# A change to a kernel

A Trainium2 kernel in Tile. Each change is traced through the code before it is run; then its result is given, and at the end why.

## The inputs

From the reference program:

~~~python
D_MODEL = 1024
BATCH = 1
SEQ = 256
DEPTH = 2
DEC_BATCH = 8
DEC_SEQ = 8
PAST_LEN = 2048
PAGE_SIZE = 128
MIX = D_MODEL
G_A = MIX // 4
G_B = MIX // 4
G_C = MIX // 4
G_D = MIX // 4
N_MIXERS = 4
HEAD_DIM = 64
A_HEADS = G_A // HEAD_DIM
CHUNK = 128
POOL_WINDOWS = (2, 4, 8, 16)
POOL_GROUPS = len(POOL_WINDOWS)
POOL_GDIM = G_B // POOL_GROUPS
POOL_BUF = max(POOL_WINDOWS) - 1
SCONV_W = 3
DCONV_W = 31
D_FF = 128 * ((8 * D_MODEL // 3 + 127) // 128)
N_ADA = 9
ALPHA = (2 * DEPTH) ** 0.25
BETA = (8 * DEPTH) ** -0.25
SPLIT_SIZES = (G_A, G_A, G_B, G_C, G_C, G_C, G_D, G_D)
IN_COLS = sum(SPLIT_SIZES)
SPLIT_POINTS = tuple(int(s) for s in np.cumsum(SPLIT_SIZES)[:-1])
kernel_name = "hymba_style_conv_pool_sgu_decoder_step"
_first_inputs = setup_inputs
_narrow_inputs = setup_inputs
~~~

The reference program's inputs, by name, type and shape:

~~~text
x_prompt: float32 [1, 256, 1024]
x_sample: float32 [8, 8, 1024]
state_pool: float32 [2, 8, 15, 256]
state_sconv: float32 [2, 8, 2, 256]
state_dconv: float32 [2, 8, 30, 256]
c_prompt: float32 [1, 1024]
c_sample: float32 [8, 1024]
ln_in_g: float32 [1024]
ln_in_b: float32 [1024]
w_ada: float32 [2, 1024, 9216]
b_ada: float32 [2, 9216]
ffn1_w_gate: float32 [2, 1024, 2816]
ffn1_w_up: float32 [2, 1024, 2816]
ffn1_w_down: float32 [2, 2816, 1024]
w_in: float32 [2, 1024, 2048]
sgu_ln_g: float32 [2, 256]
sgu_ln_b: float32 [2, 256]
sgu_w: float32 [2, 4, 128, 128]
sgu_b: float32 [2, 4, 128]
pool_w: float32 [2, 4, 64, 64]
pool_scale: float32 [2, 256]
sconv_w: float32 [2, 3, 256]
dconv_w: float32 [2, 31, 256]
dconv_b: float32 [2, 256]
conv_ln_g: float32 [2, 256]
conv_ln_b: float32 [2, 256]
out_norm_g: float32 [2, 1024]
w_out: float32 [2, 1024, 1024]
ffn2_w_gate: float32 [2, 1024, 2816]
ffn2_w_up: float32 [2, 1024, 2816]
ffn2_w_down: float32 [2, 2816, 1024]
post_ln_g: float32 [2, 3, 1024]
post_ln_b: float32 [2, 3, 1024]
~~~

## The kernel

This version passes the check below. Parts that the changes do not touch are left out, as marked.

~~~python
import numpy as np
import concourse.bass as bass
import concourse.tile as tile
from concourse import mybir
F32 = mybir.dt.float32
F32R = mybir.dt.float32r
AF = mybir.ActivationFunctionType
ALU = mybir.AluOpType
PSUM = bass.MemoryType.PSUM
P = 128
DM = 1024
NK = DM // P
L = 2
DFF = 2816
NF = DFF // P
NP_ = 256
NB = 8
NT_S = 8
NS = NB * NT_S
N = NP_ + NS
ALPHA = float((2 * L) ** 0.25)
EPS = 1e-5
EPS_RMS = 1e-6
POOL_BUF = 15
WIN = (2, 4, 8, 16)
TOKB = ((0, 128), (128, 256), (192, 320))
UP = 44
DN = 22
U_FFN1 = 0
U_DN1 = UP
U_IN = UP + DN
U_OUT = U_IN + 16
U_FFN2 = U_OUT + 8
U_DN2 = U_FFN2 + UP
U_LAYER = U_DN2 + DN
RAW_BUFS = 6
SPLIT_BUFS = 6
LOOKAHEAD = 4
CH = 5
AHEAD = (2, 2, 4, 4, 7, 8, 10)
START = "aawaawaawaa"
FIRST = (4, 6, 7)
Z_PRE = (5, 6, 7, 7)
Z_POST = (5, 6, 6, 8)
ADA_LN = (4, 4, 4, 4, 4)
ADA_FFN = (12, 4, 8, 0)
ADA_IN = (8, 4)
ADA_OUT = (4, 4)
RUN = 2
LN_ADA = (3, 2, 3)
PRESUB = 3
WO_ORDER = (0, 1, 3, 2, 6, 5, 4, 7)
WO_GROUPS = (2, 1, 3, 0)
TAIL_SPLIT = (1, (0, 0, 0, 0, 2, 1, 0, 0))
MIX_SEQ = """
    pool0 hc0 xb1 up0 val vstat up1 gc0 gb0 vnorm cconv0 gc1 hc1 gb1 mean cconv1 sub sq4 ada6 ctaps0 ctaps1 cgate0
    cgate1 stat4 pow4 vgain ada2 sq2 bc4 norm swish stat2 sq3 sgu pow2 pool1 ada2 stat3 bc2 pow3 poolmm mul2 hi2
    sq1 sgate bc3 lo2 sq0 ada2 stat1 mul3 hi3 pow1 ko0 stat0 lo3 pow0 bc1 mul1 ko1 hi1 lo1 step step bc0 mul0 hi0
    ada18 ko2 lo0 ko3 ko4 ko5
""".split()
MIX_OPS = [(w.rstrip("0123456789"), int("0" + w.lstrip("abcdefghijklmnopqrstuvwxyz"))) for w in MIX_SEQ]
PE_UNIT, PE_ADA, DVE_SPLIT, DVE_TAP = 3.3, 0.99, 1.15, 0.465
DVE_COST = {"pool": 3.5, "vstat": 1.3, "vnorm": 0.1, "cconv": 0.5, "ctaps": 1.2, "cgate": 0.4, "vgain": 2.0, "sgate": 1.0,
            "mul": 0.9, "lo": 0.8, "sub": 0.8, "norm": 0.8}
def _pcols():
    cols, n = {}, 0
    def add(name, w):
        nonlocal n
        cols[name] = (n, n + w)
        n += w
    add("ln_in_g", 8)
    add("ln_in_b", 8)
    for l in range(L):
        for i in range(3):
            add(f"pg{l}{i}", 8)
            add(f"pb{l}{i}", 8)
    for l in range(L):
        add(f"b_ada{l}", 72)
        add(f"ong{l}", 8)
        add(f"psc{l}", 2)
        add(f"dcb{l}", 2)
        add(f"clg{l}", 2)
        add(f"clb{l}", 2)
        add(f"scw{l}", 6)
        add(f"dcw{l}", 62)
    return cols, n
PC, PN = _pcols()
PLN = PC["b_ada0"][0]
PCHALF = PC["b_ada1"][0]
def ada_parts():
    order = [(0, part, q, 2) for q in (0, 2, 4, 6) for part in (0, 1)]
    for l in range(L):
        for part in range(9):
            if l == 0 and part < 2:
                continue
            order.append((l, part, 0, 8))
    return order
ADA = ada_parts()
ADA_PIECES = []
for _i, _p in enumerate(ADA):
    _n = _p[3] // 2
    ADA_PIECES += [(_i, _j, _n) for _j in range(_n)]
def ada_schedule():
    at = {0: 8}
    def spread(lo, hi, n):
        runs = n // RUN
        assert n == runs * RUN
        for i in range(runs):
            u = lo + (i * (hi - lo)) // runs
            at[u] = at.get(u, 0) + RUN
    for l in range(L):
        b = l * U_LAYER
        for i, u in enumerate((0, U_IN, U_FFN2)):
            if l or i:
                at[b + u] = ADA_LN[3 * l + i - 1]
        spread(b + 8, b + 62, ADA_FFN[2 * l])
        spread(b + U_IN + 6, b + U_OUT, ADA_IN[l])
        at[b + U_OUT] = ADA_OUT[l]
        spread(b + U_FFN2 + 8, b + U_LAYER - 6, ADA_FFN[2 * l + 1])
    assert sum(at.values()) == len(ADA_PIECES), (sum(at.values()), len(ADA_PIECES))
    return at
def ahead(u):
    return AHEAD[u] if u < len(AHEAD) else u + LOOKAHEAD + 1
class Stream:
    def __init__(self, kk):
        self.kk = kk
        self.total = L * U_LAYER
        self.at = ada_schedule()
        items, nsplit, na = [], 0, 0
        for c in START:
            if c == "a":
                items.append(("a", na))
                na += 1
            else:
                items.append(("w", nsplit // 2))
                nsplit += 2
        for u in range(self.total):
            for _ in range(self.at.get(u, 0) if u else 0):
                items.append(("a", na))
                na += 1
            while nsplit < min(ahead(u), self.total):
                if nsplit % 2 == 0:
                    items.append(("w", nsplit // 2))
                nsplit += 1
        self.items = items
        self.index = {it: i for i, it in enumerate(items)}
        self.left = [2 if it[0] == "w" else 1 for it in items]
        self.tiles = {}
        self.issued = 0
        self.u = -1
        self.pos = 8
        self.nsplit = 0
        self.ada_next = 0
        self.budget = 0
        self.keep = 0
        self.hold = False
        self.defer = False
        self.cur = None
        self.units = {}
        self.abg = []
        self.hook = None
    def pump(self):
        kk = self.kk
        while self.issued < len(self.items):
            i = self.issued
            if i >= RAW_BUFS and self.left[i - RAW_BUFS] > 0:
                break
            kind, n = self.items[i]
            t = kk.raw.tile([P, 2048], F32, tag="raw", name=f"raw{i}")
            src = kk.io["w_main"][n] if kind == "w" else kk.io["w_ada"][n]
            kk.nc.sync.dma_start(t, src)
            self.tiles[i] = t
            self.issued += 1
    def get(self, it):
        return self.tiles[self.index[it]]
    def done(self, it):
        i = self.index[it]
        self.left[i] -= 1
        if self.left[i] == 0:
            del self.tiles[i]
        self.pump()
    def split_hi(self, n):
        kk, out = self.kk, []
        while self.nsplit < min(n, self.total):
            s = self.nsplit
            it = ("w", s // 2)
            if self.index[it] not in self.tiles:
                break
            raw = self.get(it)[:, (s % 2) * 1024:(s % 2) * 1024 + 1024]
            hi = kk.sp.tile([P, 1024], F32R, tag="whi", name=f"whi{s}")
            lo = kk.sp.tile([P, 1024], F32R, tag="wlo", name=f"wlo{s}")
            kk.nc.scalar.copy(hi, raw)
            self.units[s] = (hi, lo)
            out.append((it, raw, hi, lo))
            self.nsplit += 1
        return out
    def split_lo(self, todo):
        for it, raw, hi, lo in todo:
            self.kk.nc.vector.tensor_tensor(lo, raw, hi, op=ALU.subtract)
            self.done(it)
    def split_until(self, n):
        while self.nsplit < min(n, self.total):
            todo = self.split_hi(self.nsplit + 1)
            assert todo
            self.split_lo(todo)
    def open_budget(self, u=None):
        self.budget += 2 * self.at.pop(self.u + 1 if u is None else u, 0)
    def ada(self, n):
        for _ in range(min(n, self.budget)):
            self.kk.ada_mm(self.ada_next)
            self.ada_next += 1
            self.budget -= 1
    def next_unit(self):
        kk = self.kk
        if not self.defer:
            kk.ada_adv(3)
        self.open_budget()
        nada = max(self.budget - self.keep, 0)
        self.ada(nada)
        kk.ada_adv(1)
        self.u += 1
        todo = [] if self.hold else self.split_hi(ahead(self.u))
        if self.hook:
            self.hook(self.u % U_LAYER - U_IN, nada / 2)
        self.split_lo(todo)
        assert self.nsplit > self.u
        for _ in range(min(2, len(self.abg))):
            self.abg.pop(0)()
        self.cur = self.units.pop(self.u)
        self.pos = 0
    def flush_abg(self, n):
        for _ in range(min(n, len(self.abg))):
            self.abg.pop(0)()
    def tile(self, n=1):
        if self.pos == 8:
            self.next_unit()
        assert self.pos + n <= 8
        hi, lo = self.cur
        a, b = self.pos * P, (self.pos + n) * P
        self.pos += n
        return hi[:, a:b], lo[:, a:b]
def sam(ap):
    return ap.rearrange("p (b t) -> p b t", t=NT_S)
class Kern:
    def __init__(self, tc, io, pools):
        self.tc = tc
        self.nc = tc.nc
        self.io = io
        self.raw, self.sp, self.c, self.t, self.ps = pools
        self.pend = []
        self.ada_done = set()
        self.tight = False
        self.st = Stream(self)
    def T(self, name, dt=F32):
        return self.big.tile([P, N], dt, tag="h", name=name)
    def mm(self, name, w=N):
        return self.ps.tile([P, w], F32, tag="mm", bufs=6, name=name)
    def rn(self, name):
        return self.ps.tile([P, 332], F32, tag="rn", bufs=2, name=name)
    def pc(self, name):
        a, b = PC[name]
        return self.par[:, a:b]
    def cbc(self, ap, n):
        return ap.unsqueeze(2).to_broadcast(list(ap.shape) + [n])
    def setup(self):
        nc, io = self.nc, self.io
        c = self.c
        xt = [self.sp.tile([P, DM], F32, tag="wlo", name=f"xt{b}") for b in range(3)]
# ... lines 269 to 271 left out
        self.cs = c.tile([P, NK, 32], F32, name="cs")
        self.par = c.tile([P, PN], F32, name="par")
        self.ident = c.tile([P, P], F32, name="ident")
        self.sel = c.tile([P, 54], F32, name="sel")
        nc.scalar.dma_start(self.cs, io["cT"])
        nc.scalar.dma_start(self.par, io["par"])
        nc.scalar.dma_start(self.ident, io["ident"])
        nc.scalar.dma_start(self.sel, io["sel"])
        self.st.pump()
        nc.scalar.activation(self.cs, self.cs, AF.Silu)
        self.o1024 = c.tile([P, P], F32, name="o1024")
        nc.vector.memset(self.o1024, 1.0 / 1024)
        self.k1024 = self.o1024[:, 0:1]
        self.o256 = c.tile([P, P], F32, name="o256")
        nc.vector.memset(self.o256, 1.0 / 256)
        self.mhalf = c.tile([P, 3], F32, name="mhalf")
        nc.vector.memset(self.mhalf, -0.5)
        for l in range(L):
            a0 = PC[f"b_ada{l}"][0]
            v = self.par[:, a0:a0 + 72].rearrange("p (i s k) -> p i s k", s=3, k=8)[:, :, 1:3, :]
            nc.vector.tensor_scalar(v, v, 1.0, None, op0=ALU.add)
        self.ada_sb = [c.tile([P, 72, 9], F32, name=f"ada{l}") for l in range(L)]
        mv = c.tile([P, 3, 2], F32, name="mvx")
        rs = c.tile([P, 6], F32, name="rsx")
        nc.vector.memset(mv, 1.0)
        for b in range(3):
            n = P if b < 2 else NS
            bs = self.t.tile([P, 2, 6], F32, tag="bsx", bufs=2, name=f"bsx{b}")
            for h in range(2):
                nc.vector.bn_stats(bs[:n, h, :], xt[b][:n, h * 512:(h + 1) * 512])
            nc.vector.bn_aggr(mv[:n, b, :], bs[:n])
        nc.vector.tensor_scalar(rs[:, 0:3], mv[:, :, 1], EPS, None, op0=ALU.add)
        nc.gpsimd.tensor_tensor(rs[:, 3:6], rs[:, 0:3], self.mhalf, op=ALU.pow)
        for b in range(3):
            n = P if b < 2 else NS
            nc.vector.tensor_scalar(xt[b][:n], xt[b][:n], mv[:n, b, 0:1], rs[:n, 3 + b:4 + b],
                                    op0=ALU.subtract, op1=ALU.mult)
        st = self.st
        st.open_budget(0)
        st.keep = 999
        zs = []
        pts = {}
        def turn(k):
            pt = pts[k] = self.mm(f"xtp{k}", 332)
            for b in range(3):
                n = P if b < 2 else NS
                nc.tensor.transpose(pt[:, b * P:b * P + n], xt[b][:n, k * P:(k + 1) * P], self.ident[:n, :n])
        def land(k):
            z = c.tile([P, N], F32, tag="res", bufs=8, name=f"x{k}")
            if k % 2:
                nc.scalar.copy(z, pts.pop(k)[:, 0:N])
            else:
                nc.vector.tensor_copy(z, pts.pop(k)[:, 0:N])
            zs.append(z)
        st.ada(2)
        self.ada_adv(1)
        st.ada(2)
        turn(0)
        turn(1)
        todo = st.split_hi(1)
        self.ada_adv(2)
        land(0)
        land(1)
        self.ada_adv(3)
        for k in range(2, 6):
            turn(k)
        return zs, todo, turn, land
    def setup2(self):
        nc, c = self.nc, self.c
        self.apar = c.tile([P, PLN], F32, name="apar")
        nc.vector.tensor_scalar(self.apar, self.par[:, :PLN], ALPHA, None, op0=ALU.mult)
        pm = self.rn("bmean")
        nc.tensor.matmul(pm[:, 0:PLN], self.o1024, self.apar, start=True, stop=True)
        t = c.tile([P, PLN], F32, name="bm")
        nc.vector.tensor_copy(t, pm[:, 0:PLN])
        v = t.rearrange("p (g k) -> p g k", k=8)
        for h in (4, 2, 1):
            nc.vector.tensor_tensor(v[:, :, 0:h], v[:, :, 0:h], v[:, :, h:2 * h], op=ALU.add)
        w = self.apar.rearrange("p (g two k) -> p g two k", two=2, k=8)[:, :, 1, :]
        m = t.rearrange("p (g two k) -> p g two k", two=2, k=8)[:, :, 1, 0]
        nc.vector.tensor_tensor(w, w, self.cbc(m, 8), op=ALU.subtract)
    def layer_consts(self, l):
        nc, io, c = self.nc, self.io, self.c
        self.wsT = c.tile([P, 4, P], F32, tag="wsT", name=f"wsT{l}")
        nc.sync.dma_start(self.wsT, io["wsT"][:, l])
        self.wsS = c.tile([P, 4, 64], F32, tag="wsS", name=f"wsS{l}")
        nc.sync.dma_start(self.wsS, io["wsS"][:, l])
        self.pw = c.tile([P, 2, P], F32, tag="pw", name=f"pw{l}")
        nc.sync.dma_start(self.pw, io["pw"][:, l])
        self.sgln = c.tile([P, 2, 256], F32, tag="sgln", name=f"sgln{l}")
        nc.sync.dma_start(self.sgln, io["sgln"][:, l])
        self.sgb = c.tile([P, 2, P], F32, tag="sgb", name=f"sgb{l}")
        nc.sync.dma_start(self.sgb, io["sgb"][:, l])
        if l == 0:
            self.inv = c.tile([P, 2, 17], F32, name="inv")
            nc.sync.dma_start(self.inv, io["inv"])
        nc.gpsimd.affine_select(self.wsT, self.wsT, pattern=[[0, 4], [1, P]], compare_op=ALU.is_ge,
                                fill=0.0, base=0, channel_multiplier=-1)
        nc.gpsimd.affine_select(self.wsS, self.wsS, pattern=[[0, 4], [8, 8], [1, 8]], compare_op=ALU.is_ge,
                                fill=0.0, base=64, channel_multiplier=-1)
    def ada_mm(self, h):
        nc = self.nc
        n, h = h // 2, h % 2
        i, j, npc = ADA_PIECES[n]
        nm = ADA[i][3]
        kn = NK // npc
        wt = self.st.get(("a", n)).rearrange("p (k c) -> p k c", k=kn)
        if (j, h) == (0, 0):
            if self.tight:
                self.ada_adv(3)
            self.ada_ps = self.rn(f"adp{n}") if nm == 2 else self.mm(f"adp{n}", 328)
        ps = self.ada_ps
        if nm == 2:
            for q in (2 * h, 2 * h + 1):
                for g in range(4):
                    k = g // 2 * 4 + q
                    nc.tensor.matmul(ps[32 * g:32 * g + 32, 0:P], self.cs[:, k, :],
                                     wt[:, k, g % 2 * P:g % 2 * P + P], start=(q == 0), stop=(q == 3))
        else:
            w, k = nm * 32, kn * j + h
            for g in range(4):
                nc.tensor.matmul(ps[32 * g:32 * g + 32, 0:w], self.cs[:, k, :], wt[:, h, g * w:(g + 1) * w],
                                 start=(k == 0), stop=(k == NK - 1))
        if h:
            self.st.done(("a", n))
            if j == npc - 1:
                self.pend.append([i, ps, None, 0])
    def ada_adv(self, stage, frm=0):
        nc = self.nc
        for e in self.pend:
            n, ps, ev, s = e
            l, part, m0, nm = ADA[n]
            ng = 2 if nm == 2 else 4
            w, nj, ne = nm // ng * P, nm // ng, 9 * ng
            sel = self.sel[:, 0:36] if ng == 4 else self.sel[:, 36:54]
            if s < frm:
                continue
            if s < 1 <= stage:
                ev = self.t.tile([P, 256], F32, tag="adev", bufs=2, name=f"adev{n}")
                nc.scalar.copy(ev[:, 0:w], ps[:, 0:w])
                e[2], e[3] = ev, 1
            if e[3] < 2 <= stage:
                for j in range(nj):
                    nc.tensor.matmul(ps[:, 256 + ne * j:256 + ne * j + ne], ev[:, j * P:(j + 1) * P], sel,
                                     start=True, stop=True)
                e[3] = 2
            if e[3] < 3 <= stage:
                m = part * 8 + m0
                a0 = PC[f"b_ada{l}"][0] + m
                o = self.ada_sb[l][:, m:m + nm, :].rearrange("p (g j) e -> p j g e", j=nj)
                b = self.par[:, a0:a0 + nm].rearrange("p (g j) -> p j g", j=nj)
                s_ = ps[:, 256:256 + ne * nj].rearrange("p (j g e) -> p j g e", j=nj, e=9)
                nc.vector.tensor_tensor(o, s_, b.unsqueeze(3).to_broadcast([P, nj, ng, 9]), op=ALU.add)
                e[3] = 3
                self.ada_done.add((l, part, m0))
        self.pend = [e for e in self.pend if e[3] < 3]
    def ada_step(self):
        for st in (3, 2, 1):
            self.ada_adv(st, st - 1)
    def modpars(self, l, i, gname, bname, ks):
        nc = self.nc
        k0, k1 = ks
        n = k1 - k0
        ada = self.ada_sb[l]
        assert all((l, 3 * i + p, k0 if (l, i) == (0, 0) else 0) in self.ada_done for p in (0, 1))
        if k0 == 0:
            self.A = self.t.tile([P, NK, 9], F32, tag="modA", bufs=2, name=f"A{l}{i}")
            self.B = self.t.tile([P, NK, 9], F32, tag="modB", bufs=2, name=f"B{l}{i}")
        s1 = self.t.tile([P, NK, 9], F32, tag="mods", bufs=1, name=f"s{l}{i}{k0}")
        sc = ada[:, (3 * i + 1) * 8 + k0:(3 * i + 1) * 8 + k1, :]
        sh = ada[:, 3 * i * 8 + k0:3 * i * 8 + k1, :]
        g = self.cbc(self.pc(gname)[:, k0:k1], 9)
        b = self.cbc(self.pc(bname)[:, k0:k1], 9)
        nc.vector.tensor_tensor(self.A[:, k0:k1], sc, g, op=ALU.mult)
        nc.vector.tensor_tensor(s1[:, :n], sc, b, op=ALU.mult)
        nc.vector.tensor_tensor(self.B[:, k0:k1], s1[:, :n], sh, op=ALU.add)
    def gate(self, l, i, half):
        assert (l, 3 * i + 2, 0) in self.ada_done
        src = self.ada_sb[l][:, (3 * i + 2) * 8:(3 * i + 3) * 8, :]
        if not half:
            return src
        G = self.t.tile([P, NK, 9], F32, tag="G", bufs=1, name=f"G{l}{i}")
        self.nc.vector.tensor_scalar(G, src, 0.5, None, op0=ALU.mult)
        return G
    def stat(self, S, col, srcs, w):
        n = len(srcs)
        for j, (a, b) in enumerate(TOKB):
            for i, src in enumerate(srcs):
                self.nc.tensor.matmul(S[:, col + j:col + j + 1], src[:, a:b], w, start=(i == 0), stop=(i == n - 1))
    def acc_init(self, nm):
        self.nm = nm
        self.qlast = None
        self.accS = self.t.tile([P, N], F32, tag="accS", bufs=1, name="S" + nm)
        self.accQ = self.t.tile([P, N], F32, tag="accQ", bufs=1, name="Q" + nm)
    def square(self, src, nm):
        q = self.t.tile([P, N], F32, tag="sq", bufs=2, name="sq" + nm)
        self.nc.scalar.activation(q, src, AF.Square)
        return q
    def acc_add(self, m, d):
        if m == 0:
            self.d0 = d
            self.nc.scalar.activation(self.accQ, d, AF.Square)
            return
        self.flush_q()
        self.qlast = (self.d0 if m == 1 else self.accS, d, self.square(d, f"{self.nm}{m}"))
    def flush_q(self):
        if self.qlast is not None:
            s, d, q = self.qlast
            self.nc.vector.tensor_tensor(self.accS, s, d, op=ALU.add)
            self.nc.vector.tensor_tensor(self.accQ, self.accQ, q, op=ALU.add)
            self.qlast = None
    def ln_finish(self, zs, ahead_=PRESUB):
        nc, st, nm = self.nc, self.st, self.nm
        V = nc.vector.tensor_tensor
        dl = zs[NK - 1]
        st.open_budget()
        n = ahead(st.u)
        def split(k):
            st.split_lo(st.split_hi(min(st.nsplit + k, n)))
        q7 = self.square(dl, nm + "7")
        V(self.accS, self.accS, dl, op=ALU.add)
        V(self.accQ, self.accQ, q7, op=ALU.add)
        todo = st.split_hi(min(st.nsplit + 1, n))
        rt, nt = self.rn("rb" + nm), self.rn("nb" + nm)
        v = self.t.tile([P, 9], F32, tag="lnv", bufs=2, name="v" + nm)
        S, Q = nt[:, 320:323], rt[:, 320:323]
        st.ada(LN_ADA[0])
        self.stat(S, 0, [self.accS], self.k1024)
        nc.vector.tensor_copy(v[:, 0:3], S)
        V(v[:, 6:9], v[:, 0:3], v[:, 0:3], op=ALU.mult)
        self.stat(Q, 0, [self.accQ], self.k1024)
        V(v[:, 3:6], Q, v[:, 6:9], op=ALU.subtract)
        nc.vector.tensor_scalar(v[:, 3:6], v[:, 3:6], 0.0, EPS, op0=ALU.max, op1=ALU.add)
        r = self.t.tile([P, 3], F32, tag="lnr", bufs=2, name="r" + nm)
        nc.gpsimd.tensor_tensor(r[:, 0:3], v[:, 3:6], self.mhalf, op=ALU.pow)
        self.bcast(v[:, 0:3], nt)
        for k in range(ahead_):
            V(zs[k], zs[k], nt[:, 0:N], op=ALU.subtract)
        st.split_lo(todo)
        st.ada(LN_ADA[1])
        self.bcast(r[:, 0:3], rt)
        self.ada_adv(1)
        split(1)
        self.ada_adv(2)
        st.ada(LN_ADA[2])
        return rt[:, 0:N], nt[:, 0:N]
    def bcast(self, r, ps):
        for j, (o, a, b) in enumerate(((0, 0, 128), (128, 0, 128), (256, 64, 128))):
            self.nc.tensor.matmul(ps[:, o:o + b - a], r[:, j:j + 1].to_broadcast([P, P]), self.ident[:, a:b],
                                  start=True, stop=True)
    def z_begin(self, zs, rb, mb, nm):
        self.zs, self.rb_, self.mb_, self.zn = zs, rb, mb, nm
        self.xhi, self.xlo = [], []
    def z_pair(self, k0, lead=False):
        nc = self.nc
        ks = (k0, k0 + 1)
        V = nc.vector.tensor_tensor
        xs, his, los = {}, {}, []
        groups = [(k0,), (k0 + 1,)] if lead else [ks]
        for k in ks:
            xs[k] = self.c.tile([P, N], F32, tag="xf", bufs=3, name=f"xf{self.zn}{k}")
            his[k] = self.c.tile([P, N], F32R, tag="xhi", bufs=8, name=f"xhi{self.zn}{k}")
        for grp in groups:
            if self.rb_ is not None:
                for k in grp:
                    if k >= PRESUB:
                        V(self.zs[k], self.zs[k], self.mb_, op=ALU.subtract)
                for k in grp:
                    V(self.zs[k], self.zs[k], self.rb_, op=ALU.mult)
            for k in grp:
                V(sam(xs[k][:, NP_:N]), sam(self.zs[k][:, NP_:N]), self.cbc(self.A[:, k, 1:9], NT_S), op=ALU.mult)
            for k in grp:
                V(sam(xs[k][:, NP_:N]), sam(xs[k][:, NP_:N]), self.cbc(self.B[:, k, 1:9], NT_S), op=ALU.add)
            first = lead and grp[0] == k0
            for k in grp:
                for o in (his, xs) if first else (xs,):
                    nc.scalar.activation(o[k][:, 0:NP_], self.zs[k][:, 0:NP_], AF.Identity,
                                         scale=self.A[:, k, 0:1], bias=self.B[:, k, 0:1])
                    if first and o is his:
                        nc.scalar.copy(his[k][:, NP_:N], xs[k][:, NP_:N])
            if not first:
                for k in grp:
                    nc.scalar.copy(his[k], xs[k])
        for k in ks:
            lo = self.c.tile([P, N], F32R, tag="xlo", bufs=8, name=f"xlo{self.zn}{k}")
            self.xhi.append(his[k])
            self.xlo.append(lo)
            los.append((lo, xs[k], his[k]))
        return los
    def z_lo(self, los):
        for lo, x, hi in los:
            self.nc.vector.tensor_tensor(lo, x, hi, op=ALU.subtract)
    def residual(self, gname, bname):
        for k in range(NK):
            z = self.zs[k]
            g0, b0 = PC[gname][0] + k, PC[bname][0] + k
            self.st.abg.append(lambda z=z, g0=g0, b0=b0: self.nc.scalar.activation(
                z, z, AF.Identity, scale=self.apar[:, g0:g0 + 1], bias=self.apar[:, b0:b0 + 1]))
        return self.zs
    def acc3(self, ps, w, x, first, last):
        (hi, lo), (xh, xl) = w, x
        mm = self.nc.tensor.matmul
        mm(ps, hi, xh, start=first, stop=False)
        mm(ps, hi, xl, start=False, stop=False)
        mm(ps, lo, xh, start=False, stop=last)
    def kouter(self, x, banks, first, last, mid=None):
        mm = self.nc.tensor.matmul
        ws = [self.st.tile() for _ in banks]
        xh, xl = x
        for w, b in zip(ws, banks):
            mm(b, w[0], xh, start=first, stop=False)
            mm(b, w[1], xh, start=False, stop=False)
        if mid:
            mid()
        for w, b in zip(ws, banks):
            mm(b, w[0], xl, start=False, stop=last)
    def xk(self, k):
        return self.xhi[k], self.xlo[k]
    def zchunk(self, nm, n, mid=None):
        st = self.st
        self.z_lo(self.z_pair(0, lead=True))
        self.ada_adv(1)
        banks = [self.mm(f"zc{nm}{i}") for i in range(n)]
        st.defer = st.hold = True
        u0 = st.u + 1
        for k in range(0, NK, 2):
            todo = st.split_hi(u0 + Z_PRE[k // 2])
            if k + 2 < NK:
                los = self.z_pair(k + 2)
                st.split_lo(todo)
                self.z_lo(los)
            else:
                st.split_lo(todo)
            st.split_until(u0 + Z_POST[k // 2])
            self.kouter(self.xk(k), banks, k == 0, False)
            if k == 2:
                st.defer = False
                self.ada_adv(3)
            if k == 4 and mid:
                mid()
            self.kouter(self.xk(k + 1), banks, False, k + 2 == NK)
        st.hold = False
        return banks
    def zchunk0(self, nm, gb, todo, turn, land):
        st = self.st
        def quarter(q):
            self.modpars(0, 0, gb[0], gb[1], (2 * q, 2 * q + 2))
            self.z_lo(self.z_pair(2 * q, lead=True))
        st.defer = True
        self.modpars(0, 0, gb[0], gb[1], (0, 2))
        los = self.z_pair(0, lead=True)
        st.split_lo(todo)
        self.z_lo(los)
        for k in range(2, 6):
            land(k)
        st.split_until(2)
        banks = [self.mm(f"zc{nm}{i}") for i in range(CH)]
        def piece():
            st.ada(2)
            self.ada_adv(1)
        for q in range(4):
            if q < 3:
                piece()
            self.kouter(self.xk(2 * q), banks, q == 0, False, piece if q < 3 else None)
            if q < 3:
                self.ada_adv(3)
                quarter(q + 1)
            self.kouter(self.xk(2 * q + 1), banks, False, q == 3)
            if q < 2:
                turn(6 + q)
                land(6 + q)
            if q < 3:
                st.split_until(FIRST[q])
        st.defer = False
        st.keep = 0
        return banks
    def proj(self, p):
        for k in range(NK):
            self.acc3(p, self.st.tile(), self.xk(k), k == 0, k == NK - 1)
        return p
    def ffn(self, nm, G, gb, mid, late, first):
        nc, st = self.nc, self.st
        hs = []
        with self.tc.tile_pool(name="h" + nm, bufs=2 * NF) as self.big:
            return self.ffn_body(nm, G, gb, mid, late, first, hs)
    def ffn_body(self, nm, G, gb, mid, late, first, hs):
        nc, st = self.nc, self.st
        def glu(m, pg, pu):
            sg = self.t.tile([P, N], F32, tag="sg", bufs=2, name=f"sg{nm}{m}")
            nc.scalar.activation(sg, pg, AF.Silu)
            nc.vector.tensor_tensor(sg, sg, pu, op=ALU.mult)
            hi = self.T(f"hh{nm}{m}", F32R)
            lo = self.T(f"hl{nm}{m}", F32R)
            nc.scalar.copy(hi, sg)
            nc.vector.tensor_tensor(lo, sg, hi, op=ALU.subtract)
            hs.append((hi, lo))
        if first:
            b = self.zchunk0(nm, gb, *first)
            self.setup2()
        else:
            b = self.zchunk(nm, CH)
        glu(0, b[0], b[1])
        glu(1, b[2], b[3])
        xs = self.residual(*gb)
        for m in range(2, NF):
# ... lines 677 to 683 left out
        for m in range(NK):
# ... lines 685 to 690 left out
            for k in range(NF):
                if m == NK - 1 and k == NF // 2:
                    late()
                self.acc3(po, st.tile(), hs[k], k == 0, k == NF - 1)
# ... lines 695 to 701 left out
    def evac(self, po, G, d, m):
        nc = self.nc
        t = self.t.tile([P, N], F32, tag="sg", bufs=2, name=f"evs{self.nm}{m}")
# ... lines 705 to 715 left out
    def rms_sq(self, nm, ys):
        out = []
        for j in range(2):
            q = self.mp.tile([P, N], F32, tag="rsq", bufs=4, name=f"sqrm{nm}{j}")
            self.nc.scalar.activation(q, ys[j], AF.Square)
            out.append(q)
        return out
    def rms_mul(self, l, grp, ys, rb):
        ong = self.pc(f"ong{l}")
        for j in range(2):
            kk = grp * 2 + j
            self.nc.vector.scalar_tensor_tensor(ys[j], ys[j], ong[:, kk:kk + 1], rb[:, 0:N], op0=ALU.mult, op1=ALU.mult)
    def rms_hi(self, l, grp, ys):
        res = []
        for j in range(2):
            if self.win_left:
                hi = self.mp.tile([P, N], F32R, tag="mhi", bufs=4, name=f"mh{l}{grp}{j}")
                lo = self.mp.tile([P, N], F32R, tag="mlo", bufs=4, name=f"ml{l}{grp}{j}")
            else:
                hi = self.c.tile([P, N], F32R, tag="xhi", bufs=8, name=f"mh{l}{grp}{j}")
                lo = self.c.tile([P, N], F32R, tag="xlo", bufs=8, name=f"ml{l}{grp}{j}")
            self.nc.scalar.copy(hi, ys[j])
            res.append((hi, lo))
        return res
    def rms_lo(self, ys, res):
        for j in range(2):
            self.nc.vector.tensor_tensor(res[j][1], ys[j], res[j][0], op=ALU.subtract)
    def mixers(self, l, gb, G, late):
        with self.tc.tile_pool(name=f"mix{l}", bufs=1) as self.mp:
            return self.mix_body(l, gb, G, late)
    def mix_body(self, l, gb, G, late):
        nc, st, io, tp, mp = self.nc, self.st, self.io, self.t, self.mp
        nm = f"m{l}"
        par = self.par
        outs = []
        V = nc.vector
        def Y(name):
            return mp.tile([P, N], F32, tag="y", bufs=8, name=name)
        eD, cD, eB, eBs, eC, eCs = [], [], [], [], [], []
        for j in range(2):
            a = mp.tile([P, 286], F32, name=f"eD{l}{j}")
            b = mp.tile([P, 40, 38], F32, tag="cD", bufs=2, name=f"cD{l}{j}")
# ... lines 758 to 761 left out
        for j in range(2):
            for lst, lss, w, nme in ((eB, eBs, 15, "b"), (eC, eCs, 2, "c")):
                a = mp.tile([P, w + NP_], F32, name=f"e{nme}{l}{j}")
                b = mp.tile([P, NB, w + 8], F32, name=f"es{nme}{l}{j}")
# ... lines 766 to 769 left out
        def sig_table():
            t = mp.tile([P, 1], F32, name=f"sgt{l}")
            nc.scalar.activation(t, self.mhalf[:, 0:1], AF.Sigmoid)
# ... lines 773 to 776 left out
        aD = [mp.tile([P, N], F32, name=f"aD{l}{j}") for j in range(2)]
        sgs = []
        for j in range(2):
            sg = tp.tile([P, N], F32, tag="sg", bufs=2, name=f"sgm{l}{j}")
# ... lines 781 to 785 left out
        def dtap0(j):
            halo = bass.AP(tensor=eD[j].tensor, offset=eD[j].offset, ap=[eD[j].ap[0], [8, 32], [1, 38]])
            nc.scalar.copy(cD[j][:, 0:32, :], halo)
            nc.scalar.activation(aD[j].rearrange("p (c t) -> p c t", t=8), cD[j][:, :, 0:8], AF.Identity,
                                 scale=par[:, w0 + j:w0 + j + 1], bias=par[:, b0 + j:b0 + j + 1])
            outs.append((io["o_dp"][l, j], eD[j][:, 256:286]))
            nc.scalar.dma_start(io["o_ds"][l, j], cD[j][:, 32:40, 8:38])
        def dtap(i, j):
            o = aD[j].rearrange("p (c t) -> p c t", t=8)
            wv = par[:, w0 + 2 * i + j:w0 + 2 * i + j + 1]
            return lambda: V.scalar_tensor_tensor(o, cD[j][:, :, i:i + 8], wv, o, op0=ALU.mult, op1=ALU.add)
        taps = [dtap(i, j) for i in range(1, 31) for j in range(2)]
        self.credit = 1.5
        def hook(u, nada):
            self.credit = min(self.credit, 1.0) + PE_UNIT + PE_ADA * nada - DVE_SPLIT
            while taps and self.credit > 0.0:
                taps.pop(0)()
                self.credit -= DVE_TAP
        st.hook = hook
        def bcopy(j, px):
            nc.scalar.copy(eB[j][:, 15:271], px[:, 0:NP_])
            nc.scalar.copy(eBs[j][:, :, 15:23], sam(px[:, NP_:N]))
            outs.append((io["o_bp"][l, j], eB[j][:, 256:271]))
            outs.append((io["o_bs"][l, j], eBs[j][:, :, 8:23]))
        yA, yB, yC, pl, gu, mix, vs = [], [], [], [], [], {}, {}
        def pool(j):
# ... lines 812 to 814 left out
            sp = [mp.tile([P, 271], F32, tag="sp", bufs=2, name=f"s{i}p{l}{j}") for i in range(2)]
            ss = [mp.tile([P, NB, 23], F32, tag="ss", bufs=2, name=f"s{i}s{l}{j}") for i in range(2)]
# ... lines 817 to 833 left out
        def pool_mm():
            for jj in range(2):
                pb = self.mm(f"pb{l}{jj}")
                nc.tensor.matmul(pb, self.pw[:, jj, :], pl[jj], start=True, stop=True)
                yb = pl[jj]
                a = PC[f"psc{l}"][0] + jj
                nc.scalar.activation(yb, pb, AF.Copy, scale=par[:, a:a + 1])
                yB.append(yb)
        vb = []
        mv = tp.tile([P, 3, 2], F32, tag="mv", bufs=1, name=f"mv{l}")
        rv = tp.tile([P, 9], F32, tag="rv", bufs=1, name=f"rva{l}")
        def value():
            pv = [self.mm(f"pv{l}{b}", 256) for b in range(3)]
            for k in range(NK):
                hi, lo = st.tile(2)
                for b, (s, e) in enumerate(TOKB):
                    f, la = k == 0, k == NK - 1
                    nc.tensor.matmul(pv[b], self.xhi[k][:, s:e], hi, start=f, stop=False)
                    nc.tensor.matmul(pv[b], self.xhi[k][:, s:e], lo, start=False, stop=False)
                    nc.tensor.matmul(pv[b], self.xlo[k][:, s:e], hi, start=False, stop=la)
            for b in range(3):
                v = mp.tile([P, 256], F32, name=f"v{l}{b}")
                nc.scalar.activation(v, pv[b], AF.Gelu)
                vb.append(v)
        def up(j):
            pu = self.proj(self.mm(f"u{l}{j}"))
            g = Y(f"gu{l}{j}")
            nc.scalar.activation(g, pu, AF.Gelu)
            gu.append(g)
        def v_stat():
            for b in range(3):
                bs = tp.tile([P, 6], F32, tag="bs", bufs=3, name=f"bs{l}{b}")
                V.bn_stats(bs, vb[b])
                V.bn_aggr(mv[:, b, :], bs)
            V.tensor_scalar(rv[:, 0:3], mv[:, :, 1], EPS, None, op0=ALU.add)
            nc.gpsimd.tensor_tensor(rv[:, 3:6], rv[:, 0:3], self.mhalf, op=ALU.pow)
        def v_norm():
            V.scalar_tensor_tensor(rv[:, 6:9], mv[:, :, 0], -1.0, rv[:, 3:6], op0=ALU.mult, op1=ALU.mult)
            for b in range(3):
                nc.scalar.activation(vb[b], vb[b], AF.Identity, scale=rv[:, 3 + b:4 + b], bias=rv[:, 6 + b:7 + b])
        def v_gain():
            for i, op in ((0, ALU.mult), (1, ALU.add)):
                for b in range(3):
                    V.tensor_tensor(vb[b], vb[b], self.sgln[:, i, :], op=op)
            outs.append((io["o_vp"][l], vb[1]))
            outs.append((io["o_vs"][l], vb[2][64:128, :]))
        pts = []
        def spatial():
            for jj in range(2):
                pt = self.mm(f"pm{l}{jj}")
                for hh in range(2):
                    h = 2 * jj + hh
                    o = pt[64 * hh:64 * hh + 64]
                    for cc in range(2):
                        nc.tensor.matmul(o[:, cc * P:(cc + 1) * P], vb[cc][:, h * 64:(h + 1) * 64],
                                         self.wsT[:, h, :], start=True, stop=True)
                    nc.tensor.matmul(o[:, NP_:N], vb[2][64:128, h * 64:(h + 1) * 64],
                                     self.wsS[64:128, h, :], start=True, stop=True)
                pts.append(pt)
        def spatial_gate():
            for jj, pt in enumerate(pts):
                y = tp.tile([P, N], F32, tag="sg", bufs=2, name=f"yA{l}{jj}")
                bP = self.sgb[:, jj, :].unsqueeze(1).to_broadcast([P, 2, P])
                bS = self.sgb[:, jj, 0:8].unsqueeze(1).to_broadcast([P, 8, 8])
                V.tensor_tensor(y[:, 0:NP_].rearrange("p (c t) -> p c t", c=2),
                                pt[:, 0:NP_].rearrange("p (c t) -> p c t", c=2), bP, op=ALU.add)
                V.tensor_tensor(sam(y[:, NP_:N]), sam(pt[:, NP_:N]), bS, op=ALU.add)
                V.tensor_tensor(gu[jj], gu[jj], y, op=ALU.mult)
                yA.append(gu[jj])
        s0 = PC[f"scw{l}"][0]
        gcs, phc, pgb = [], [], []
        def cgin(j):
            pgc = self.proj(self.mm(f"gc{l}{j}"))
            g = tp.tile([P, N], F32, tag="sg", bufs=2, name=f"gcs{l}{j}")
            nc.scalar.copy(g, pgc)
            gcs.append(g)
        def chin(j):
            phc.append(self.proj(self.mm(f"hc{l}{j}")))
        def cbin(j):
            p = self.proj(self.mm(f"gb{l}{j}"))
            g = Y(f"gbs{l}{j}")
            nc.scalar.copy(g, p)
            pgb.append(g)
        def cconv(j):
            e, es = eC[j], eCs[j]
            V.tensor_tensor(e[:, 2:258], phc[j][:, 0:NP_], gcs[j][:, 0:NP_], op=ALU.mult)
            V.tensor_tensor(es[:, :, 2:10], sam(phc[j][:, NP_:N]), sam(gcs[j][:, NP_:N]), op=ALU.mult)
            outs.append((io["o_cp"][l, j], e[:, 256:258]))
            outs.append((io["o_cs"][l, j], es[:, :, 8:10]))
            y = Y(f"yC{l}{j}")
            yC.append(y)
            wv = par[:, s0 + j:s0 + j + 1]
            nc.scalar.activation(y[:, 0:NP_], e[:, 0:NP_], AF.Copy, scale=wv)
            nc.scalar.activation(sam(y[:, NP_:N]), es[:, :, 0:8], AF.Copy, scale=wv)
        def ctaps(j):
            e, es, y = eC[j], eCs[j], yC[j]
            for i in (1, 2):
                wv = par[:, s0 + 2 * i + j:s0 + 2 * i + j + 1]
                for o, s in ((y[:, 0:NP_], e[:, i:i + NP_]), (sam(y[:, NP_:N]), es[:, :, i:i + 8])):
                    V.scalar_tensor_tensor(o, s, wv, o, op0=ALU.mult, op1=ALU.add)
        def cgate(j):
            V.tensor_tensor(yC[j], yC[j], pgb[j], op=ALU.mult)
# ... lines 936 to 942 left out
        def mx(k):
            return mix[WO_GROUPS[k // 2]][k % 2]
        def ko(k):
            if k == 0:
                banks.extend(self.mm(f"wo{l}{m}") for m in range(CH))
                self.tight = True
            self.kouter(mx(k), banks, k == 0, False)
        def mean(_):
            while taps:
                taps.pop(0)()
            rr[5] = self.rn(f"cmn{l}")
            for j in range(2):
                nc.tensor.matmul(rr[5][:, 0:N], self.o256, aD[j], start=(j == 0), stop=(j == 1))
        def sub(_):
            for j in range(2):
                V.tensor_tensor(aD[j], aD[j], rr[5][:, 0:N], op=ALU.subtract)
        def sq(grp):
            qs[grp] = self.rms_sq(f"{l}{grp}", ys[grp])
        def stat(grp):
            rr[grp] = self.rn(f"rr{l}{grp}")
            self.stat(rr[grp][:, 320:323], 0, qs[grp], self.o256[:, 0:1])
        def pw_(grp):
            v = rv_[grp] = tp.tile([P, 6], F32, tag="rmv", bufs=4, name=f"rv{l}{grp}")
            V.tensor_scalar(v[:, 0:3], rr[grp][:, 320:323], EPS if grp == 4 else EPS_RMS, None, op0=ALU.add)
            nc.gpsimd.tensor_tensor(v[:, 3:6], v[:, 0:3], self.mhalf, op=ALU.pow)
        def bc(grp):
            self.bcast(rv_[grp][:, 3:6], rr[grp])
        def mul(grp):
            self.rms_mul(l, grp, ys[grp], rr[grp])
        def hi(grp):
            mix[grp] = self.rms_hi(l, grp, ys[grp])
        def lo(grp):
            self.rms_lo(ys[grp], mix[grp])
        def norm(_):
            for j in range(2):
                V.tensor_tensor(aD[j], aD[j], rr[4][:, 0:N], op=ALU.mult)
        def swish(_):
            for j in range(2):
                g0, b0 = PC[f"clg{l}"][0] + j, PC[f"clb{l}"][0] + j
                nc.scalar.activation(aD[j], aD[j], AF.Silu, scale=par[:, g0:g0 + 1], bias=par[:, b0:b0 + 1])
        def ada(n):
            for _ in range(n):
                self.ada_step()
                st.ada(1)
        def win(fn):
            def go(arg):
                fn(arg)
                self.win_left -= 1
                if not self.win_left:
                    self.xhi, self.xlo = [], []
                    st.open_budget()
                    st.keep = 999
            return go
        def taps_(n):
            for _ in range(min(n, len(taps))):
                taps.pop(0)()
                self.credit -= DVE_TAP
# ... lines 1000 to 1008 left out
        st.ada(999)
        self.tight = False
        st.keep = 0
        self.ada_adv(3)
# ... lines 1013 to 1015 left out
        st.hook = None
        st.hold = True
        def split(n):
            st.split_until(min(st.nsplit + n, ahead(st.u) + 1))
        split(TAIL_SPLIT[0])
        late()
        for i, m in enumerate(WO_ORDER):
            po = banks[m] if m < CH else self.mm(f"wo{l}{m}")
            for k in range(6 if m < CH else 0, NK):
                self.acc3(po, st.tile(), mx(k), k == 0, k == NK - 1)
            split(TAIL_SPLIT[1][i])
            self.evac(po, Gt, xs[m], m)
            if m < NK - 1:
# ... lines 1029 to 1032 left out
        mix.clear()
        st.hold = False
        return xs
    def run(self):
# ... lines 1037 to 1039 left out
        for l in range(L):
            def late(l=l, i=1):
                self.ada_adv(3)
                if i < 3:
                    self.modpars(l, i, f"pg{l}{i - 1}", f"pb{l}{i - 1}", (0, NK))
                elif l + 1 < L:
                    self.modpars(l + 1, 0, f"pg{l}2", f"pb{l}2", (0, NK))
            if l == 0:
                self.z_begin(xs, None, None, "f0")
            else:
                self.z_begin(xs, *self.ln_finish(xs), f"f{l}")
            xs = self.ffn(f"f{l}", lambda: self.gate(l, 0, True), (gname, bname),
                          lambda: self.layer_consts(l), late, rest if l == 0 else None)
            gname, bname = f"pg{l}0", f"pb{l}0"
            self.z_begin(xs, *self.ln_finish(xs), f"m{l}")
            xs = self.mixers(l, (gname, bname), lambda: self.gate(l, 1, False), lambda: late(i=2))
            gname, bname = f"pg{l}1", f"pb{l}1"
            self.z_begin(xs, *self.ln_finish(xs), f"h{l}")
            xs = self.ffn(f"h{l}", lambda: self.gate(l, 2, True), (gname, bname), lambda: None,
                          lambda: late(i=3), None)
            gname, bname = f"pg{l}2", f"pb{l}2"
# ... lines 1061 to 1071 left out
def tile_trunk(tc, io):
    with tc.tile_pool(name="raw", bufs=RAW_BUFS) as raw, \
         tc.tile_pool(name="sp", bufs=SPLIT_BUFS) as sp, \
         tc.tile_pool(name="c", bufs=1) as c, \
         tc.tile_pool(name="t", bufs=1) as t, \
         tc.tile_pool(name="ps", bufs=1, space=PSUM) as ps:
        with tc.manual_schedule():
            Kern(tc, io, (raw, sp, c, t, ps)).run()
def _tiles(w):
    k, m = w.shape
    return w.reshape(k // P, P, m // P, P).transpose(0, 2, 1, 3)
def _ffn_tiles(wg, wu, wd, ch):
    g, u, d = _tiles(wg), _tiles(wu), _tiles(wd)
    out = []
    head = [(w, m) for m in range(3) for w in (g, u)]
    for k in range(NK):
        out += [w[k, m] for w, m in head[:ch]]
    for w, m in head[ch:] + [(w, m) for m in range(3, NF) for w in (g, u)]:
        out += [w[k, m] for k in range(NK)]
    for m in range(NK):
        out += [d[k, m] for k in range(NF)]
    return out
def _mix_tiles(wi, wo):
# ... lines 1095 to 1104 left out
    for k in ks[:6]:
        out += [o[k, m] for m in range(CH)]
    for m in WO_ORDER:
        out += [o[k, m] for k in (ks[6:] if m < CH else ks)]
    return out
# ... lines 1110 to 1130 left out
        l, part, m0, nm = ADA[p]
# ... lines 1132 to 1136 left out
    def put(name, v):
        s, e = PC[name]
        par[:, s:e] = v.reshape(e - s, P).T
# ... lines 1140 to 1185 left out
_OUTS = {
# ... lines 1187 to 1196 left out
def kernel(**inputs):
    import concourse.bacc as _bacc
    from concourse.bass_utils import run_bass_kernel_spmd as _run
    arrays = _layout({k: np.asarray(v) for k, v in inputs.items()})
    nc = _bacc.Bacc("TRN2", target_bir_lowering=False, num_devices=1, dynamic_dma_scratch_size=1024)
    io = {}
    for name, v in arrays.items():
        io[name] = nc.dram_tensor("in_" + name, v.shape, mybir.dt.from_np(v.dtype), kind="ExternalInput").ap()
    for name, s in _OUTS.items():
        io[name] = nc.dram_tensor("out_" + name, s, F32, kind="ExternalOutput").ap()
# ... lines 1207 to 1211 left out
    def stp(v, w):
        return np.ascontiguousarray(v.reshape(L, DM // 4, w).transpose(0, 2, 1))[:, None]
    def sts(v, w):
        return np.ascontiguousarray(v.reshape(L, DM // 4, NB, w).transpose(0, 2, 3, 1))
# ... lines 1216 to 1225 left out
~~~

## The check

Each version is built for the chip and then run in the instruction-level simulator with its race detector on. The run must end, and the outputs must be finite and agree with the reference within bounds. A version can fail by a data race, a semaphore race, a deadlock, NaN or inf, wrong values, a read of memory that it has not written, or a refusal by the build. The simulator fills memory that was never written with NaN and refuses most reads of bytes that still belong to an earlier tile. Tile gives a tile its slot at its first write; tiles of one tag take their slots in the order in which the code first writes them, while other ready work may be reordered; a deadlock over slots is found when the kernel is built. The race detector takes semaphore waits and drains, with what follows from them, as order. Queue order serves between TensorE's matmuls and transposes, except in the row-tile case below; on another engine it does not order a compute instruction's write after an earlier compute instruction's read, whatever the distance. It also counts as data races, when nothing orders them, two engines on one PSUM bank and 32-partition quadrant, reads included; two matmuls from different row tiles of one tiling mode into one bank and quadrant; and two Pool instructions in which different Q7 cores both read or both write the same 16 partitions, the cores being counted from each operand's start partition. A wait on an engine's compute instruction covers its earlier compute instructions. Most reads of SBUF or PSUM bytes last written under another tensor's name are refused, padding included.

## Change 1, to the kernel above

~~~diff
--- before.py
+++ after.py
@@ -49,9 +49,9 @@
 RUN = 2
 LN_ADA = (3, 2, 3)
 PRESUB = 3
-WO_ORDER = (0, 1, 3, 2, 6, 5, 4, 7)
+WO_ORDER = (0, 5, 1, 2, 6, 3, 4, 7)
 WO_GROUPS = (2, 1, 3, 0)
-TAIL_SPLIT = (1, (0, 0, 0, 0, 2, 1, 0, 0))
+TAIL_SPLIT = (1, (0, 1, 0, 1, 0, 0, 0, 0))
 MIX_SEQ = """
     pool0 hc0 xb1 up0 val vstat up1 gc0 gb0 vnorm cconv0 gc1 hc1 gb1 mean cconv1 sub sq4 ada6 ctaps0 ctaps1 cgate0
     cgate1 stat4 pow4 vgain ada2 sq2 bc4 norm swish stat2 sq3 sgu pow2 pool1 ada2 stat3 bc2 pow3 poolmm mul2 hi2
~~~

### Trace

1. The diff has two hunks.
- `WO_ORDER` goes from (0,1,3,2,6,5,4,7) to (0,5,1,2,6,3,4,7). It touches the output projection's tail loop: the weight order, the "mm" PSUM slots, and the order of `self.evac(po, Gt, xs[m], m)`.
- `TAIL_SPLIT[1]` goes from (0,0,0,0,2,1,0,0) to (0,1,0,1,0,0,0,0). It touches the "whi"/"wlo" slots (6 each) and the "raw" slots (6).

2. Weight order. The host side emits `for m in WO_ORDER: out += [o[k, m] for k in (ks[6:] if m < CH else ks)]`, and the loop consumes `range(6 if m < CH else 0, NK)` in the same order. The count is 30 (six `kouter` of 5) + 5·2 + 3·8 = 64 tiles, or 8 units. Both sides read the same constant, so values match.

3. Unit positions, layer 0, U_OUT = 82. After `kouter`, 30 tiles are used, so u = 85. New ends: m=0 at 32, m=5 at 40 (u=86), m=1 at 42, m=2 at 44 (u=87), m=6 at 52 (u=88), m=3 at 54, m=4 at 56, m=7 at 64 (u=89).

4. Does `assert self.nsplit > self.u` hold with `hold` set? Entering u=85, `split_hi(ahead(85))` reaches 90. `split(TAIL_SPLIT[0])` makes 91. After m=5: min(92, ahead(86)+1 = 92) = 92. After m=2: min(93, 93) = 93. The last unit entered is 89, so it holds.

5. Are the slots free? Units 86..91 are six live at 92, and unit 91 takes the slot of unit 85, last read by m=0. At 93, units 87..92 are live, and unit 92 takes the slot of unit 86, last read at tile 40 by m=5. Those matmuls were issued earlier, so no cycle arises.

6. Are the raw tiles present for `assert todo`? The items run a1..a4, w43, w44, w45, w46, a5..a8, w47. Item w45 needs a1 done and w46 needs a2 done; `ada6` in `MIX_SEQ` finished these. Units 90 to 92 are therefore available.

7. The old tail ended at 94, the new at 93. `ln_finish` has n = ahead(89) = 94 and `todo = st.split_hi(min(st.nsplit + 1, n))`, which takes unit 93 from w46. The following `zchunk` then starts from 94 as before. Unit 94 needs w47, which needs w45 finished, and that is done at 92. Closed.

8. PSUM slots. `banks` holds five of six "mm" slots; m=5 takes the sixth. m=6 can take the slot freed by m=0 or m=5, both evacuated by then; m=7 has further freed ones. No deadlock.

9. Does evacuation order matter for the layer-norm sums? `acc_add(m, d)` has two special cases: `if m == 0` stores `self.d0 = d` and writes `accQ`; otherwise `self.qlast = (self.d0 if m == 1 else self.accS, d, ...)`. Nothing else printed initialises `accS`: `acc_init` only creates the tile, and the only printed writes are `flush_q` and `ln_finish`. So m=1 must be the second call, as in the old order 0,1,3.

10. New order by hand. m=0 sets d0. m=5 queues (accS, d5, q5). m=1's call runs `flush_q`: `tensor_tensor(self.accS, s, d, op=ALU.add)` with s = accS. That is the first write of this `accS` tile, and it reads the tile in the same instruction. The slot (bufs=1) holds bytes of the previous `accS` tile, left by the preceding FFN norm, under another name. m=1 then queues d0, and its flush would overwrite the sum with d0 + d1, dropping d5 as well.

11. Is the argument really m? The call to `acc_add` lies in left-out lines (`evac`, or those under `if m < NK - 1:`). The printed evidence is `self.evac(po, Gt, xs[m], m)`, the parameter name `m`, and `ln_finish`, which adds `zs[NK - 1]` as the missing last index. An enumerate index i would avoid the fault, but i is printed only for `TAIL_SPLIT`. This stays a residual doubt.

12. `accQ` is written by m=0's Square first, so it stays sound in either order. m=7 remains last, so `ln_finish` adds the right final tile.

13. Weighing: the split, slot and weight-order changes close. The accumulator start depends on m=1 coming second, and the new order puts m=5 there. If m is passed on, the first failure is the read of the unwritten `accS` in the first mixer tail, on every schedule, met before the wrong sums matter. The forecast is a refused read of another tile's bytes.

Verdict before the run: it reads memory that it has not written, or goes out of bounds (chance of passing: 24 in 100).

### Result

The version read memory that it had not written, or went out of bounds.

~~~text
RuntimeError: Attempt to read data for sbuf tensor Sm0_4114 (id: 540) accessed memory that's potentially conflicting with
  - Sf0_2068 (line 464, 
~~~

## Trying a fix

Step 10 found this fault. `Sm0_4114` is the first mixer's `accS` from `acc_init`, and `Sf0_2068` is the preceding FFN's tile in its single slot; the message is cut after line 464. The second call must supply `d0`, whatever its m.

~~~diff
--- before.py
+++ after.py
@@ -474,5 +474,6 @@
             return
         self.flush_q()
-        self.qlast = (self.d0 if m == 1 else self.accS, d, self.square(d, f"{self.nm}{m}"))
+        self.qlast = (self.d0, d, self.square(d, f"{self.nm}{m}"))
+        self.d0 = self.accS
     def flush_q(self):
         if self.qlast is not None:
~~~

After m=0, the call for m=5 queues the first tile as left addend, and every later call queues `accS`, so the first flush writes it whole and no sum is dropped. The FFN order 0, 1, 2 gives the same operands as before. No tile or slot is added. What remains is a left-out reader of `d0`, or a second fault of the new split positions hidden behind the first; both look unlikely. Chance of passing: 86 in 100.

The patched version passed the check.

The pass confirms the repair of `acc_add` together with both changed constants; it does not show how far the numbers lie inside the bounds, and the patched version was not run on a chip. The patch cures the fault: the second call starts the sum from the first tile, whatever its index. It adds no tile or slot, and gives up no part of the change. `accQ` needs no such mend, since the m=0 call writes it whole.

## Why change 1 failed

The rule that decides the case is that most reads of bytes last written under another tensor's name are refused; it comes from the check. Before the change, m=1 was the second call in the mixer order 0, 1, 3, which protected these lines.

By the code a chip would be harmed too (not run): m=1's own flush overwrites accS with d0 + d1, losing d5, so the layer-norm mean and variance would be wrong.

The trace in hindsight. Steps 9 and 10 decided it, and they hold. One detail is false: step 1 counts two hunks, but the diff has one hunk with two changed lines; nothing later rests on it. Recounted: 30 + 10 + 24 = 64 tiles; nsplit runs 91, 92, 93 against the old 94; w47 is six items after w45.

Step 11's doubt, whether the argument is the block index m, rested on left-out lines. The failure in the mixer's sum tile, and the pass of a patched version that replaces the test `m == 1`, settle it. That pass supports steps 2 to 8 on weight order, splits and slots, since the patched version keeps both changed constants. Step 10's dropped d5 was not reached in the failing run; it follows from the code.

To carry over. When a change permutes a loop's processing order, check every test on the loop index (such as `m == 0` or `m == 1`) that really means "first call" or "second call", and find which instruction first writes the accumulator.
